# A change to a kernel

A Trainium2 kernel in raw Bass. Each change is traced through the code before it is run; then its result is given, and at the end why.

## The inputs

From the reference program:

~~~python
D_MODEL = 1024
BATCH = 1
SEQ = 512
DEPTH = 2
N_HEADS = 16
HEAD_DIM = 64
A_HEADS = 8
B_HEADS = 8
MOBA_BLOCK = 256
MOBA_TOPK = 3
MOBA_Q_CHUNK = 64
IDX_HEADS = 16
IDX_DIM = 64
DSA_TOPK_MAX = 256
DSA_Q_CHUNK = 128
DILATED_PATTERNS = ((128, 1), (512, 4), (2048, 16))
REL_BUCKETS = 32
REL_MAX_DIST = 128
D_FF = 2816
CONV_WIDTH = 3
RMS_EPS = 1e-6
DEPTH_2 = 1
CTX_LEN = 256
GRID_W = 64
BRANCH_WIDTH = 512
N_BRANCH = 3
A_KV_HEADS = 2
WINDOW = 128
B_KV_HEADS = 2
C_HEADS = 4
C_DK = 128
C_DV = 128
CHUNK = 64
BLOCK = 128
CONV_W = 3
ROPE_THETA = 10000.0
AXIS_ROPE_DIM = HEAD_DIM // 2
N_MOD = 6
EPS = 1e-6
NEG_BIG = -1e30
PROJ_SIZES = (A_HEADS * HEAD_DIM, A_KV_HEADS * HEAD_DIM, A_KV_HEADS * HEAD_DIM,
              B_HEADS * HEAD_DIM, B_KV_HEADS * HEAD_DIM, B_KV_HEADS * HEAD_DIM,
              C_HEADS * C_DK, C_HEADS * C_DK, C_HEADS * C_DK, C_HEADS * C_DV, C_HEADS * C_DV,
              N_BRANCH * D_MODEL)
PROJ_WIDTH = sum(PROJ_SIZES)
def setup_inputs(seed=0):
    out = dict(first_inputs(seed))
    for name, value in second_inputs(seed + 1).items():
        if name != "x":
            out[name + "_2"] = value
    return out
def setup_inputs(seed=0):
    import zlib
    import numpy as np
    out = dict(_drawn_inputs(seed))
    spreads = {}
    factors = {'idx_k_norm': 4.696,
     'attn_norm': 2.96,
     'final_norm': 2.809,
     'ctx_2': 4.4,
     'b_mod_2': 2.826,
     'norm_mix_2': 7.284,
     'norm_ffn_2': 9.971,
     'sink_a_2': 8.0,
     'qn_b_2': 8.0,
     'kn_b_2': 8.0,
     'gn_c_2': 8.0,
     'b_dw_2': 23.633}
    for name, (base, spread) in spreads.items():
        noise = np.random.default_rng([zlib.crc32(name.encode()), seed]).standard_normal(out[name].shape)
        drawn = base * np.exp(spread * noise) if base else spread * noise
        out[name] = jnp.asarray(drawn.astype(out[name].dtype))
    for name, factor in factors.items():
        out[name] = (out[name] * factor).astype(out[name].dtype)
    return out
~~~

## The kernel

This version passes the check below. Parts that the changes do not touch are left out, as marked.

~~~python
import math
from contextlib import ExitStack
import numpy as np
import concourse.bass as bass
from concourse import mybir
F = mybir.dt.float32
R = mybir.dt.float32r
U8 = mybir.dt.uint8
ALU = mybir.AluOpType
ACT = mybir.ActivationFunctionType
AX = mybir.AxisListType
S = 512
# ... lines 13 to 18 left out
BIG = 1e30
# ... lines 20 to 83 left out
    def up(self, step, by=1):
        self.n += by
        self.value[step] = self.n
        return self.sem, by
    def at(self, step):
        return self.sem, 0 if self.counting else self.value[step]
# ... lines 90 to 97 left out
        self.do, self.seen = do, {}
    def wait_ge(self, sem, value):
        if self.seen.get(id(sem), 0) < value:
            self.do.wait_ge(sem, value)
            self.seen[id(sem)] = value
# ... lines 103 to 106 left out
def build_in(nc, t, out, ctx):
# ... lines 108 to 125 left out
    psum = ctx.enter_context(nc.psum_tensor("psum", [128, 4096], F))
    ps = [psum[:, i * 1024:i * 1024 + 1024] for i in range(4)]
    bank = [psum[:, i * 512:i * 512 + 512] for i in range(8)]
# ... lines 129 to 132 left out
    def in_blocks(x):
        return x.rearrange("p (i n) -> p i n", n=128)
    def turned(x):
        return x.rearrange("p (i n) -> p i n", n=128)[:, :, ::-1]
# ... lines 137 to 156 left out
    den = sb("den", [128, 16, 4])
# ... lines 158 to 164 left out
    Sp = sb("Sp", [128, 2, S])
    Pr = sb("Pr", [128, 2, 2, S])
    PT = sb("PT", [128, 2, 4, S])
    mix_at = top[0]
    mixH = sb("mixH", [128, 8, S], R)
    mixL = sb("mixL", [128, 8, S], R)
    qT = sb("qT", [128, 3, S])
    kT = sb("kT", [128, 3, S])
    vR = sb("vR", [128, 3, 4, 128])
# ... lines 174 to 179 left out
    rl, wit = Pr, Sp[:, 0, :]
# ... lines 181 to 213 left out
    nothing = sb("nothing", [128, 1])
    top[0] = hc_at + 16384
    SP = sb("SP", [128, 2, 2, 769])
# ... lines 217 to 272 left out
        both = x[:, a:a + 2 * step].rearrange("p (u m) -> p u m", u=2)[:, :, 0:S]
# ... lines 274 to 280 left out
        both = PS[:, b_ - 1:b_ - 1 + 2 * 769].rearrange("p (u m) -> p u m", u=2)[:, :, 0:S:2 * b_]
# ... lines 282 to 296 left out
    ident = C("ident")
# ... lines 298 to 305 left out
    ev_a, ev_v = signal("ev_a"), signal("ev_v")
# ... lines 307 to 312 left out
    sc_mm, sc_rl, sc_acc, tk_s = signal("sc_mm"), signal("sc_rl"), signal("sc_acc"), signal("tk_s")
    vt_mm, vt_c = signal("vt_mm"), signal("vt_c")
    at_b = signal("at_b")
    at_s, at_bz, at_i, at_m, at_x, at_r, at_p, at_t, at_c, at_pv, at_fh, at_low = (
        signal("at_" + x) for x in ("s", "bz", "i", "m", "x", "r", "p", "t", "c", "pv", "fh", "low"))
    ah_p = signal("ah_p")
# ... lines 319 to 336 left out
    at = {u: n for n, u in enumerate(units)}
# ... lines 338 to 422 left out
    def ac_scale(ac, z, n, to=rs):
        ac.wait_ge(*tot.at(z))
        ac.wait_ge(*eps_s.at(0))
        ac.do.activation(to[:, :n], bank[7][:, :n], ACT.Ln, scale=1.0 / D,
                         bias=eps_t[:, 0:1]).then_inc(*rs_ln.up(z))
# ... lines 428 to 445 left out
        ins = pe.do.matmul(bank[7][:, tokens(t)], C("ones"), ssum[:, tokens(t)], start=True, stop=k == 7)
# ... lines 447 to 451 left out
    def ac_half_scale(ac, z, t):
        ac.wait_ge(*tot.at((z, t)))
        ac.wait_ge(*eps_s.at(0))
        ac.do.activation(rs[:, tokens(t)], bank[7][:, tokens(t)], ACT.Ln, scale=1.0 / D,
                         bias=eps_t[:, 0:1]).then_inc(*rs_ln.up((z, t)))
        ac.wait_ge(*rs_ln.at((z, t)))
        ac.do.activation(rs[:, tokens(t)], rs[:, tokens(t)], ACT.Exp, scale=-0.5).then_inc(*rs_s.up((z, t)))
# ... lines 459 to 478 left out
    def ve_half_tile(ve, key, n, m, t, scale):
# ... lines 480 to 482 left out
        ve.do.scalar_tensor_tensor(x_, bank[tile_banks[m, t]][:, tokens(t)], scale, x_, ALU.mult,
                                   ALU.add).then_inc(*x_s.up((key, m) if t else (key, m, 0)))
# ... lines 485 to 489 left out
    def ac_half_high(ac, k, t):
        ac.wait_ge(*hf_s.at(("ffn2", k, t)))
        ac.do.activation(hH[:, k, tokens(t)], hf[k % 2][:, tokens(t)], ACT.Identity,
                         bias=shift_f(k)).then_inc(*hh_s.up(("ffn2", k, t)))
    def ve_half_low(ve, k, t):
        ve.wait_ge(*hh_s.at(("ffn2", k, t)))
        ve.do.scalar_tensor_tensor(hL[:, k, tokens(t)], hf[k % 2][:, tokens(t)], shift_f(k),
                                   hH[:, k, tokens(t)].bitcast(F), ALU.add, ALU.subtract).then_inc(*hl_v.up(("ffn2", k, t)))
    def ac_gain(ac, z, k):
        ac.do.activation(hH[:, k, :], xt(k), ACT.Identity, scale=M(z, k, k + 1)).then_inc(*hh_s.up((z, k)))
# ... lines 500 to 503 left out
    def pe_factor(pe, layer):
        pe.wait_ge(*rs_s.at(f"attn{layer}"))
# ... lines 506 to 543 left out
    def ac_begin(ac):
        ac.wait_ge(*d_raw[0].at(0))
        ac.do.activation(flat_of(wHb, 0)[:, 0:512], flat_of(rawb, 0)[:, 0:512], ACT.Copy).then_inc(*half_hi.up(0))
        ac.do.activation(flat_of(wHb, 0)[:, 512:1024], flat_of(rawb, 0)[:, 512:1024], ACT.Copy).then_inc(*w_hi.up(0))
# ... lines 548 to 571 left out
    def ve_first_low(ve, high, low, a):
        ve.wait_ge(*high.at(0))
        ve.do.tensor_tensor(flat_of(wLb, 0)[:, a:a + 512], flat_of(rawb, 0)[:, a:a + 512],
                            flat_of(wHb, 0)[:, a:a + 512].bitcast(F), ALU.subtract).then_inc(*low.up(0))
    def ve_table(ve):
        ve.wait_ge(*tab.at(0))
        ve.wait_ge(*d_mrow.at(0))
        ve.do.tensor_tensor(mrow[:, 0:512], bank[4][0:32, :], mrow[:, 0:512], ALU.add).then_inc(*tab_v.up(0))
        ve.do.tensor_tensor(mrow[:, 512:TOEP], bank[5][0:32, 0:TOEP - 512], mrow[:, 512:TOEP],
                            ALU.add).then_inc(*tab_v.up(1))
    class Unit:
        def __init__(self, layer, u, name, index, kind, c, half=0):
            self.layer, self.u, self.n, self.kind, self.c, self.half = layer, u, at[name, index], kind, c, half
            self.name, self.index = name, index
            self.bank = bank[u] if name == "we" and u < 2 else bank[2 + u % 2]
            self.ticks = KTS[name]
    def layer_units(layer):
        names = [("we", 0, "ki", 0)] + [("we", 1 + c, "qi", c) for c in range(8)] if layer == 0 else []
        for p in range(8):
            for i, kind in enumerate("qkv"):
                names.append(("we", 9 + (p // 4) * 12 + 4 * i + p % 4, kind, p) if layer == 0 else
# ... lines 593 to 598 left out
    def evicted(x):
        if x.kind == "ki":
            return ev_v.at((x.n, "w"))
        if x.kind in ("q", "k") or x.kind == "qi" and x.c % 2 == 0:
            return ev_v.at(x.n)
        if x.kind == "v":
            return vt_c.at((x.layer, x.c))
        if x.kind == "wo":
            return x_s.at(((x.name, x.half), x.c))
        return ev_a.at(x.n)
    def layer_order(a):
        if a.layer == 1:
            out_ = [("ticks", 24)]
# ... lines 612 to 627 stand in the diff
                    next(ticks)
            elif what == "half":
# ... lines 630 to 635 stand in the diff
        for rest in (ticks, steps):
            for _ in rest:
                raise AssertionError("a layer's order is short")
    def pe_fill(pe, layer):
        def turn(x):
            pe.wait_ge(*ev_a.at(x.n))
            for i in range(4):
                ins = pe.do.transpose(x.bank[:, i * 128:i * 128 + 128], hf[x.c % 2][:, i * 128:i * 128 + 128], ident)
            ins.then_inc(*vt_mm.up((layer, x.c)))
        def mixed(half):
            def ready(k):
                pe.wait_ge(*at_low.at((attn[layer].key, 4 * half + k)))
            return lambda k: mixH[:, 4 * half + k, :], lambda k: mixL[:, 4 * half + k, :], ready
        for x in fill[layer]:
            if x.u >= (2 if layer else 4):
                pe.wait_ge(*evicted(fill[layer][x.u - 2]))
            elif layer == 1:
                pe.wait_ge(*up_s.at((0, 21, "g")))
            if x.kind == "wo":
                high, low, ready = mixed(x.half)
                part = (high, low, x.bank, ready)
            else:
                part = late_part(pe, x.bank) if x.kind == "qi" else h_part(pe, f"attn{layer}", x.bank)
            before_ = fill[layer][x.u - 1] if x.u else x
            for i, _ in enumerate(pe_steps(pe, x.n, [part], 1)):
                if i == 3 and before_.kind == "v":
                    turn(before_)
                if i == 1 and x.kind == "qi" and x.c == 1:
                    pe_first_norm(pe)
                if i == 3 and x.kind == "qi" and x.c == 2:
                    pe_factor(pe, 0)
                if i == 7 and x.kind == "qi" and x.c == 4:
                    pe_index_key(pe)
                if i == 1 and layer and x.u == 1:
                    pe_total(pe, "attn1", S)
                if i == 2 and layer and x.u == 2:
                    pe_factor(pe, 1)
                yield
    def ac_fill(ac, layer):
        def turn(x):
            ac.wait_ge(*vt_mm.at((layer, x.c)))
            if x.c >= 3:
                ac.wait_ge(*at_pv.at((attn[layer].key, x.c - 3)))
            ac.wait_ge(*rt_c.at(layer))
            for b in range(4):
                ins = ac.do.activation(vR[:, x.c % 3, b, :], x.bank[:, b * 128:b * 128 + 128], ACT.Identity,
                                       scale=rsT[:, b, 0:1])
            ins.then_inc(*vt_c.up((layer, x.c)))
        for x in fill[layer]:
            before_ = fill[layer][x.u - 1] if x.u else x
            for i in range(x.ticks):
                if i == 3 and before_.kind == "v":
                    turn(before_)
                if i < x.ticks - 1:
                    yield
            if x.kind == "qi":
                if x.c % 2:
                    ac.wait_ge(*gemm.at(x.n))
                    ac.do.activation(turned(qi(x.c)[:, late]), in_blocks(x.bank[:, late]), ACT.Copy).then_inc(*ev_a.up(x.n))
# ... lines 695 to 698 left out
            elif x.kind == "v":
# ... lines 700 to 702 left out
                elif x.c == 0 and layer == 0:
                    ac.wait_ge(*ev_v.at((at["we", 0], "w")))
                ac.do.activation(hf[x.c % 2][:], x.bank, ACT.Copy).then_inc(*ev_a.up(x.n))
# ... lines 706 to 715 left out
    def ve_fill(ve, layer):
        for x in fill[layer]:
            for i in range(x.ticks):
                if i == x.ticks // 2 and x.u:
                    ve_low(ve, fill[layer][x.u - 1].n + 3)
                if i < x.ticks - 1:
                    yield
            if x.kind == "qi":
                if x.c % 2 == 0:
                    ve.wait_ge(*gemm.at(x.n))
                    ve.do.tensor_copy(turned(qi(x.c)[:, late]), in_blocks(x.bank[:, late])).then_inc(*ev_v.up(x.n))
                if x.c == 1:
                    ve_index_factors(ve)
                elif x.c == 2:
                    ve_factor(ve, 0)
                elif x.c == 4:
                    ve_index_key(ve)
            elif x.kind in ("q", "k"):
# ... lines 734 to 740 stand in the diff
                    ve.do.scalar_tensor_tensor(turned(qT[:, x.c % 3, :]), in_blocks(x.bank), -0.125, in_blocks(rs[:]),
                                               ALU.mult, ALU.mult).then_inc(*ev_v.up(x.n))
                else:
                    ve.do.tensor_tensor(kT[:, x.c % 3, :], x.bank, rs[:], ALU.mult).then_inc(*ev_v.up(x.n))
                if layer and x.kind == "k" and x.u == 1:
                    ve_factor(ve, 1)
# ... lines 747 to 755 left out
    def sp_fill(sp, layer):
        for x in fill[layer]:
            for i in range(x.ticks):
                if i == x.ticks // 2 and x.u:
                    sp_raw(sp, fill[layer][x.u - 1].n + 6)
                if i < x.ticks - 1:
# ... lines 762 to 764 left out
            if x.kind == "qi" and x.c == 2:
                sp_table(sp)
            yield
    def qi(c):
        return (qiA, qiB)[c // 4][:, c % 4, :]
    def pe_index_key(pe):
        pe.wait_ge(*ik_sq.at(0))
        pe.do.matmul(bank[6], C("blk"), sq[0][:], start=True, stop=True).then_inc(*ik_mm.up(0))
        pe.wait_ge(*ev_v.at((at["we", 0], "t")))
        pe.wait_ge(*tab_v.at(1))
        for i in range(4):
            ins = pe.do.transpose(bank[5][:, i * 16:i * 16 + 16], wit[64:80, i * 128:i * 128 + 128],
                                  C("ident", 64, 80)[64:80, :])
        ins.then_inc(*ik_t.up(0))
    def ac_index_key(ac):
        ac.wait_ge(*ev_v.at((at["we", 0], "k2")))
# ... lines 781 to 783 left out
        ac.do.activation(ssum[:], bank[6], ACT.Ln, scale=1.0 / 64, bias=eps_t[:, 0:1]).then_inc(*ik_ln.up(0))
        ac.wait_ge(*ik_ln.at(0))
        ac.do.activation(ssum[:], ssum[:], ACT.Exp, scale=-0.5).then_inc(*ik_rs.up(0))
    def ve_index_factors(ve):
        ve_table(ve)
        k = at["we", 0]
        ve.wait_ge(*rs_s.at("attn0"))
        ve.wait_ge(*gemm.at(k))
        ve.do.tensor_tensor(kiT[0:64, :], bank[0][0:64, :], rs[0:64, :], ALU.mult).then_inc(*ev_v.up((k, "k")))
        ve.do.tensor_tensor(kiT[64:128, :], bank[0][0:64, :], rs[0:64, :], ALU.mult).then_inc(*ev_v.up((k, "k2")))
        ve.do.scalar_tensor_tensor(hf[0][64:80, :], bank[0][64:80, :], 0.25, rs[64:80, :], ALU.mult,
                                   ALU.mult).then_inc(*ev_v.up((k, "w")))
        ve.wait_ge(*ev_v.at((k, "w")))
        ve.do.tensor_tensor(turned(wit[64:80, :]), in_blocks(hf[0][64:80, :]), in_blocks(rs[64:80, :]),
                            ALU.mult).then_inc(*ev_v.up((k, "t")))
    def ve_index_key(ve):
        ve.wait_ge(*ik_rs.at(0))
        ve.wait_ge(*ev_v.at((at["we", 0], "k2")))
# ... lines 802 to 824 stand in the diff
        W = index_item(n)[2]
# ... lines 826 to 832 stand in the diff
        ve.wait_ge(*sc_rl.at(n))
        ve.wait_ge(*ik_w.at(0))
        for u in range(2):
            h = 2 * c + u
            w_ = wiR[:, i, h:h + 1]
# ... lines 838 to 844 stand in the diff
            ve.wait_ge(*sc_acc.at((n, 1)))
            ve.wait_ge(*d_cn.at(0))
            ve.do.tensor_tensor(sco[i][:, W - 128:W], sco[i][:, W - 128:W], C("causal"),
                                ALU.add).then_inc(*tk_s.up((i, "c")))
    def ve_keep(ve):
        for i in range(1, 4):
# ... lines 851 to 859 left out
            ve.do.tensor_scalar(sco[i][:], sco[i][:], -2e38, BIG, ALU.is_gt, ALU.mult).then_inc(*tk_s.up(i))
# ... lines 861 to 864 left out
    def wide_parts(s, u):
# ... lines 866 to 868 left out
        else:
            blocks = [b for b in (i - 1, i) if b >= 0] + [4, 5] + [b for b in (i + 1,) if b < 4]
            runs = [len(blocks[:blocks.index(4)]), 2] + [1] * (i < 3)
# ... lines 872 to 875 left out
        runs = [(u, r) for r in range(len(wide_parts(s, 0)[2])) for u in range(2)]
# ... lines 877 to 886 left out
    def pe_wide_turn(pe, s, n):
        k = wide_turns.index((s, n))
        if k >= 2:
            pe.wait_ge(*at_c.at(("wide", *wide_turns[k - 2])))
# ... lines 891 to 897 left out
    def pe_wide(pe):
        for s in range(wide_n + 2):
            if s < wide_n:
                g, c, i = wide_at(s)
                if s:
                    pe.wait_ge(*at_m.at(("wide", s - 1, 1)))
# ... lines 904 to 911 left out
                for u, r in wide_issue(s):
                    blocks, at0, runs = wide_parts(s, u)
                    n_, r0 = sum(runs[:r]), 64 * u
# ... lines 915 to 921 left out
                ins.then_inc(*at_s.up(("wide", s)))
            if s >= 2:
                q = s - 2
                g, c, i = wide_at(q)
                if i == 0 and q:
                    pe.wait_ge(*at_fh.at(("wide", q // 4 - 1)))
# ... lines 928 to 930 left out
                pe.wait_ge(*at_c.at(("wide", q, len(wide_groups(q)) - 1)))
                parts = [wide_parts(q, u)[0] for u in range(2)]
                nb = len(parts[0])
                for k in range(nb):
                    for u in range(2):
                        c0 = 64 * u
# ... lines 937 to 947 left out
    def ac_wide_turn(ac, s, n):
# ... lines 949 to 953 left out
        ac.do.activation(PU[:, 4 * n:4 * n + w_, :], bank[5 + k % 2][:, :128 * w_].rearrange("p (e n) -> p e n", n=128),
                         ACT.Copy).then_inc(*at_c.up(("wide", s, n)))
    def ac_wide(ac):
        for s in range(wide_n + 2):
            if s < wide_n:
                g, c, i = wide_at(s)
                lo, hi = g, 1 + wide_width(s)
                for u in range(2):
                    h = 8 * g + 2 * c + u
                    ac.wait_ge(*at_m.at(("wide", s, u)))
                    ac.do.activation(SP[:, s % 2, u, lo:hi], SP[:, s % 2, u, lo:hi], ACT.Exp, scale=-1.0,
                                     bias=mn[:, h:h + 1, i], accum_out=den[:, h:h + 1, i]).then_inc(*at_x.up(("wide", s, u)))
# ... lines 966 to 977 left out
            if s >= 2 and (s - 2) % 4 == 3:
# ... lines 979 to 984 left out
                ac.do.activation(mixed2[:, 4 * g + c, :], bank[7], ACT.Copy).then_inc(*at_fh.up(("wide", q // 4)))
            yield
    def ve_wide(ve):
        for s in range(wide_n + 2):
            if s < wide_n:
                g, c, i = wide_at(s)
                W = wide_width(s)
                ve.wait_ge(*at_s.at(("wide", s)))
# ... lines 993 to 997 left out
                for u in range(2):
# ... lines 999 to 1002 left out
                    bias = nothing[:, 0:1].to_broadcast([128, W]) if g else band[:, 128:640] if i == 0 else band[:, 0:W]
                    o = wide_parts(s, u)[1]
                    ve.do.tensor_tensor_reduce(SP[:, s % 2, u, 1:1 + W], psum[:, o:o + W], bias, 1.0, BIG if g else sink,
                                               ALU.add, ALU.min, mn[:, h:h + 1, i]).then_inc(*at_m.up(("wide", s, u)))
            yield
            if s < wide_n:
                g, c, i = wide_at(s)
                W = wide_width(s)
# ... lines 1011 to 1013 left out
                dcol = den[:, h:h + 2, i]
                ve.do.reciprocal(dcol, dcol).then_inc(*at_r.up(("wide", s)))
                ve.wait_ge(*at_r.at(("wide", s)))
                for u in range(2):
                    p_ = SP[:, s % 2, u, 1:1 + W]
                    ve.do.tensor_scalar(p_, p_, den[:, h + u:h + u + 1, i], None, ALU.mult).then_inc(*at_p.up(("wide", s, u)))
            elif s == wide_n:
                ve.wait_ge(*at_t.at(("wide", s - 2, 2)))
                ve_forget(ve, 0, 0)
            yield
    def beside(steps, more, late=0):
        for n, _ in enumerate(steps):
            for _ in range(3 if n < 2 else 1 if n < 32 or n < 63 and n % 2 == late else 2 if n >= 64 - late else 0):
                more()
# ... lines 1028 to 1062 stand in the diff
            if 1 <= s <= 32:
                q = s - 1
                pe.wait_ge(*at_p.at((a.key, q, 0)))
# ... lines 1066 to 1081 stand in the diff
                for u in range(2):
                    h = 2 * p + u
                    ac.wait_ge(*at_m.at((a.key, s, u)))
                    ac.do.activation(Pr[:, s % 2, u, :W], Sp[:, u, :W], ACT.Exp, scale=-1.0, bias=mn[:, h:h + 1, i],
                                     accum_out=den[:, h:h + 1, i]).then_inc(*at_x.up((a.key, s, u)))
# ... lines 1087 to 1127 stand in the diff
                ve.do.reciprocal(dcol, dcol).then_inc(*at_r.up((a.key, s)))
                ve.wait_ge(*at_r.at((a.key, s)))
                for u in range(1 if a.layer == 0 else 2):
                    h = 2 * p + u
                    p_ = Pr[:, s % 2, u, :128 * (i + 1)]
                    ve.do.tensor_scalar(p_, p_, den[:, h:h + 1, i], None, ALU.mult).then_inc(*at_p.up((a.key, s, u)))
            yield
# ... lines 1135 to 1141 stand in the diff
                s = 4 * (p - 2) + 3
                sp.wait_ge(*at_m.at((a.key, s, h % 2)))
                if is_masked(a, s):
                    sp.wait_ge(*at_bz.at((a.key, s, h % 2)))
            elif a.key == "E0":
                sp.wait_ge(*d_toep.at(0))
# ... lines 1148 to 1160 left out
    def ve_toeplitz(ve, a):
        def bias(h, i, s, u):
            if is_masked(a, s):
                ve.wait_ge(*at_bz.at((a.key, s, u)))
                return sq[u][:, :128 * (i + 1)]
            ve.wait_ge(*d_tm[h % 4].at((a.key, h)))
            return tm[h % 4][:, 384 - 128 * i:512]
        return bias
# ... lines 1169 to 1175 stand in the diff
                po.wait_ge(*d_tm[h % 4].at((a.key, h)))
                po.wait_ge(*tk_s.at(i))
                if k:
                    po.wait_ge(*at_m.at((a.key, steps[k - 1], u)))
                else:
                    po.wait_ge(*(ik_mm.at(0), tot.at("attn0"))[u])
                po.do.tensor_tensor(sq[u][:, :W], tm[h % 4][:, 384 - 128 * i:512], sco[i][:],
                                    ALU.add).then_inc(*at_bz.up((a.key, s, u)))
    def ac_last_total(ac, z):
        ac.wait_ge(*tot.at({"ffn0": "attn0", "attn1": "ffn0", "ffn1": "attn1", "ctx": "ffn1", "end1": "ctx",
                            "final": ("ffn2", 1)}[z]))
        if z == "ffn0":
            ac.wait_ge(*at_m.at(("E0", 31, 1)))
# ... lines 1189 to 1198 left out
    def ve_add(ve, key, m, b, n):
        ve.wait_ge(*gemm.at(n))
        ve.wait_ge(*x_before(key, m))
        ve.do.tensor_tensor(xt(m), b, xt(m), ALU.add).then_inc(*x_s.up((key, m)))
# ... lines 1203 to 1217 left out
    def ve_mods(ve, layer, these):
        for u in these:
            W_ = mbuf[u % 4]
            ve.wait_ge(*d_mod[u % 4].at(u))
            for r_ in range(mod_rows(u)):
# ... lines 1223 to 1226 left out
                ve.do.tensor_tensor_reduce(W_[:] if last else mjunk[:], W_[:], cbc[r_][:], 1.0, M("bmod", u, u + 1),
                                           ALU.mult, ALU.add, modT[:, u, r_:r_ + 1]).then_inc(*mo_v.up((u, r_)))
    def sp_mod(sp, u, start):
        if u % 24 >= 4:
            sp.wait_ge(*mod_last(u - 4))
        elif start is not None:
            start(sp)
        sp.do.dma_start(mbuf[u % 4][:], t["wmod"][u]).then_inc(*d_mod[u % 4].up(u, 16))
    def sp_mods(sp, layer, these):
        for u in these:
# ... lines 1237 to 1243 left out
    small = {0: ("cw0", "cb0"), 1: ("cw1", "cb1"), 2: ("dw2", "db2")}
    normed = {0: "ffn0", 1: "ffn1", 2: "ffn2"}
    onward = {0: "attn1", 1: "end1", 2: "final"}
    last_mix = (at["wo0", 15], at["wo1", 15], at["wout", 7])
    def ffn_free(lane, layer):
        if layer == 0:
# ... lines 1250 to 1256 stand in the diff
            lane.wait_ge(*at_low.at(("C1", 7)))
        else:
            lane.wait_ge(*gemm.at(at["wout", 7]))
            lane.wait_ge(*m_l.at(7))
            lane.wait_ge(*x_s.at(("wout", 7)))
    def pe_ffn(pe, layer):
        up, down, z = f"up{layer}", f"dn{layer}", normed[layer]
        if layer < 2:
            pe.wait_ge(*at_low.at((attn[layer].key, 7)))
        else:
            pe_first_units(pe)
        for half in range(2):
            for j in range(HALF):
                n = half * HALF + j
                for what, u, b in (("v", n, j % 2), ("g", 22 + n, 2 + j % 2)):
# ... lines 1272 to 1280 left out
                    elif what == "v":
                        pe.wait_ge(*at_m.at((attn[layer].key, 31, 1)))
# ... lines 1283 to 1289 left out
            for m in range(8):
# ... lines 1291 to 1296 left out
                else:
                    pe.wait_ge(*(x_s.at(("wout", (6, 7, 5)[m])) if layer == 2 else at_low.at((attn[layer].key, 7))))
                steps = pe_steps(pe, at[down, half * 8 + m], [(tiles(gH), tiles(gL), bank[4 + m % 3], ready)], 1)
                if m == 0:
                    first = steps
                if m < 2:
                    for _ in range(HALF - 1):
                        next(steps)
                if layer == 1 and half == 1 and m == 7:
                    for _ in range(HALF - 2):
                        next(steps)
# ... lines 1308 to 1351 left out
    def ac_ffn(ac, layer):
        up, down, z = f"up{layer}", f"dn{layer}", normed[layer]
# ... lines 1354 to 1370 left out
        for half in range(2):
            for j in range(HALF):
                n = half * HALF + j
                q = j % 2
                for what, u, b, dst in (("v", n, q, cv), ("g", 22 + n, 2 + q, cg_)):
# ... lines 1376 to 1387 left out
                    ac.do.activation(dst[q][:], bank[b] if layer == 2 else scaled[what][:], ACT.Identity, scale=M(cw, j0 * 44 + u, j0 * 44 + u + 1),
                                     bias=M(cb, u, u + 1)).then_inc(*cv_a.up((layer, n, what)))
# ... lines 1390 to 1396 left out
                ac.do.activation(gH[:, j, :], sg[q][:], ACT.Copy).then_inc(*gh_s.up((layer, n)))
# ... lines 1398 to 1409 left out
            for m in range(8):
# ... lines 1411 to 1418 left out
                if half == 1:
# ... lines 1420 to 1439 left out
                    if layer == 1 and m < 4:
                        ffn1_hidden_done(ac)
                        for k in (2 * m, 2 * m + 1):
                            ac.wait_ge(*hf_s.at(("ctx", k)))
                            ac.do.activation(hcH[:, k, :], hx[k % 2][:], ACT.Identity,
                                             bias=shift_c(k)).then_inc(*hh_s.up(("ctx", k)))
    def ve_ffn(ve, layer, scale=None):
        up, down, z = f"up{layer}", f"dn{layer}", normed[layer]
# ... lines 1448 to 1566 left out
        up, down = f"up{layer}", f"dn{layer}"
# ... lines 1568 to 1666 left out
        ac.do.activation(factor, b, ACT.Ln, scale=1.0 / 64, bias=eps_t[:, 0:1]).then_inc(*hn_ln.up(key))
# ... lines 1668 to 1670 left out
        ac.do.activation(factor, factor, ACT.Exp, scale=-0.5).then_inc(*hn_rs.up(key))
# ... lines 1672 to 1682 left out
        ins = pe.do.matmul(o, L[:, k, :], high(k), start=False, stop=k == kt - 1)
# ... lines 1684 to 1751 left out
        ac.do.activation(qtmp[c], bank[b], ACT.Copy, scale=(-0.125, 1.0)[g]).then_inc(*ev_a.up(n))
# ... lines 1753 to 1832 left out
        for key in ropes2:
# ... lines 1834 to 1909 left out
    def g_order():
        out_ = [("ticks", 0, 2), ("sc", 0, 0), ("fa", 0, 1), ("fb", 0, 0), ("ticks", 0, 2), ("fv", 0, 1), ("sc", 0, 1),
# ... lines 1912 to 1946 left out
        return bank[1] if gate_of[n] in (0, 2) else bank[0]
# ... lines 1948 to 1956 left out
        return ev_a.at(n if what in "qsg" else (n, "ctx"))
# ... lines 1958 to 1961 left out
        for n, what in fill_units(h):
# ... lines 1963 to 1983 left out
        for n, what in fill_units(h):
# ... lines 1985 to 2020 left out
        for n, what in fill_units(h):
# ... lines 2022 to 2029 left out
    def ticks(gens, make, lane, h, n):
# ... lines 2031 to 2115 left out
    def ac_to_end(ac, h, d):
# ... lines 2117 to 2122 left out
        for i in range(3):
            a = 128 * (i + d)
            last = a + (127, 0)[d]
            ins = ac.do.activation(kd[d][:, 128 * i:128 * i + 128], prefix(d, a, a + 128), ACT.Exp, scale=-1.0,
                                   bias=prefix(d, last, last + 1))
# ... lines 2128 to 2324 left out
    def po_recurrence(po):
        g_begin(po)
        for x in order_g:
# ... lines 2328 to 2336 left out
            elif what == "w" and d == 1:
# ... lines 2338 to 2340 left out
                po.do.tensor_tensor(x_at(h, 1)[:, 1, :], key(0, 0, S), key(1, 0, S), ALU.add).then_inc(*g_zi.up(h))
# ... lines 2342 to 2356 left out
    def pe_merge(pe):
# ... lines 2358 to 2372 left out
        steps = [pe_steps(pe, at["wout", m], [(tiles(mH), lambda k: mLs[k][:], bank[4 + m], lambda k: pe.wait_ge(*m_l.at(k)))], 1)
                 for m in range(2)]
        for one in steps:
            for _ in range(KD - 1):
                next(one)
        for one in steps:
# ... lines 2379 to 2387 left out
    def ac_merged(ac, m):
        ac.wait_ge(*m_p.at((m, 2)))
        ac.do.activation(mH[:, m, :], accs[m], ACT.Copy).then_inc(*m_h.up(m))
# ... lines 2391 to 2424 left out
    def ve_merge(ve):
# ... lines 2426 to 2448 left out
        for m in range(6):
# ... lines 2450 to 2452 left out
            ve.do.scalar_tensor_tensor(xt(m), bank[4 + m % 3], modT[:, 16 + m, 0:1], xt(m), ALU.mult,
                                       ALU.add).then_inc(*x_s.up(("wout", m)))
# ... lines 2455 to 2463 left out
    def po_merge(po):
        for n, (m, br) in enumerate(MERGE):
            if br:
# ... lines 2467 to 2469 left out
                po.do.tensor_tensor(accs[m], accs[m], tmp[n % 2][:], ALU.add).then_inc(*m_p.up((m, br)))
            if br == 2:
# ... lines 2472 to 2475 left out
                po.do.tensor_tensor(mLs[m][:], accs[m], mH[:, m, :].bitcast(F), ALU.subtract).then_inc(*m_l.up(m))
# ... lines 2477 to 2493 left out
                sp.do.dma_start(XT[:, 0:2, :], t["park"][:, 0:2, :]).then_inc(*d_back[0].up(0, 16))
        sp_units(sp, "wout", 0, 8)
    def shift_f(k):
        return modT[:, 24 + k, 0:1]
    def tensor_program(pe):
        pe.wait_ge(*warm_s.at(0))
# ... lines 2500 to 2506 stand in the diff
        pe_block2(pe)
        gens = {}
        beside(pe_wide(pe), lambda: ticks(gens, pe_heads, pe, 0, 1))
        pe_recurrence(pe, gens)
        pe_merge(pe)
        pe_ffn(pe, 2)
    def scalar_program(ac):
        ac.do.preload_act_table_set("natural_log_exp_and_others")
        ac_begin(ac)
        follow(E0, ac_fill(ac, 0), ac_pairs(ac, E0), lambda n: ac_index(ac, n))
        ac_ffn(ac, 0)
        ac_second(ac)
        follow(C1, ac_fill(ac, 1), ac_pairs(ac, C1))
# ... lines 2520 to 2522 left out
        beside(ac_wide(ac), lambda: ticks(gens, ac_heads, ac, 0, 1), 1)
# ... lines 2524 to 2527 left out
        for m in (6, 7):
            ac.wait_ge(*x_s.at((("dn2", 1), m)))
            ac_half_square(ac, "final", m, 1)
            for k in range(7) if m == 6 else (7,):
                ac.wait_ge(*sq_s.at(("final", k, 1) if k >= 6 else ("final", k)))
                x_ = xt(k)[:, tokens(1)]
                ac.do.activation(x_, x_, ACT.Copy, scale=M("final2", k, k + 1)).then_inc(*fin_g.up(k))
        ac_half_scale(ac, "final", 1)
    def vector_program(ve):
        ve_begin(ve)
        follow(E0, ve_fill(ve, 0), ve_pairs(ve, E0, ve_toeplitz(ve, E0)), lambda n: ve_index(ve, n), ve_keep(ve))
        ve_ffn(ve, 0)
        follow(C1, ve_fill(ve, 1), ve_pairs(ve, C1, ve_toeplitz(ve, C1)))
# ... lines 2541 to 2545 left out
        beside(ve_wide(ve), lambda: ticks(gens, ve_heads, ve, 0, 1), 1)
# ... lines 2547 to 2668 left out
def lay(i):
# ... lines 2670 to 2695 left out
    we = g["w_in_even"][0]
# ... lines 2697 to 2729 left out
~~~

## The check

Each version is built for the chip and then run in the instruction-level simulator with its race detector on. The run must end, and the outputs must be finite and agree with the reference within bounds. A version can fail by a data race, a semaphore race, a deadlock, NaN or inf, wrong values, a read of memory that it has not written, or a refusal by the build. The simulator fills memory that was never written with NaN and refuses most reads of bytes that still belong to an earlier tile.

## Change 1, to the kernel above

~~~diff
--- before.py
+++ after.py
@@ -612,16 +612,17 @@
             per = [(3, 3)] * 28 + [(2, 2)] * 6 + [(0, 0)]
             last = 8 + 32
         else:
-            out_ = [("ticks", 72)]
+            out_ = [("ticks", 54)]
             for n in range(24):
-                out_ += [("ticks", 1), ("index", n), ("ticks", 1)] + ([("keep", 1)] if n >= 8 else [])
-            per = [(3, 3)] * 24 + [(2, 1)] * 10 + [(0, 0)]
+                out_ += [("ticks", 1)] + ([("scores", n)] if n % 3 == 0 else [])
+                out_ += [("index", n), ("ticks", 1)] + ([("keep", 1)] if n >= 11 else [])
+            per = [(4, 3)] * 18 + [(3, 3)] * 6 + [(2, 1)] * 10 + [(0, 0)]
             last = 2 + 32
         for s, (n, m) in enumerate(per):
-            keep = [("keep", 3 if s % 4 == 0 else 2)] if a.layer == 0 and s < 16 else []
+            keep = [("keep", 3 if s % 2 == 0 else 2)] if a.layer == 0 and s < 16 else []
             out_ += [("half", s), ("ticks", n), ("half", s)] + keep + [("ticks", m)]
         return out_ + [("ticks", last)]
-    def follow(a, ticks, steps, index=None, keep=None):
+    def follow(a, ticks, steps, index=None, keep=None, scores=None):
         for what, n in layer_order(a):
             if what == "ticks":
                 for _ in range(n):
@@ -630,6 +631,9 @@
                 next(steps)
             elif what == "index" and index is not None:
                 index(n)
+            elif what == "scores" and scores is not None:
+                for i in range(n, n + 3):
+                    scores(i)
             elif what == "keep" and keep is not None:
                 for _ in range(n):
                     next(keep, None)
@@ -734,7 +738,7 @@
                 ve.wait_ge(*gemm.at(x.n))
                 ve.wait_ge(*rs_s.at(f"attn{layer}"))
                 if x.c >= 3:
-                    ve.wait_ge(*at_s.at((attn[layer].key, 4 * (x.c - 3) + 3)))
+                    ve.wait_ge(*at_s.at((attn[layer].key, 4 * (x.c - 3) + 2)))
                 elif layer and x.u == 0:
                     ffn0_done(ve)
                 if x.kind == "q":
@@ -802,23 +806,33 @@
         ve.do.scalar_tensor_tensor(kiT, kiT, M("idxk"), ssum[:], ALU.mult, ALU.mult).then_inc(*ik_k.up(0))
         ve.wait_ge(*ik_t.at(0))
         ve.do.tensor_copy(wiR[:].rearrange("p a b -> p (a b)"), bank[5][:, 0:64]).then_inc(*ik_w.up(0))
+    index_items = [(1, c) for c in range(7)] + [(2, 0), (2, 1), (2, 2), (1, 7)] + [(2, c) for c in range(3, 8)]
+    index_items += [(3, c) for c in range(8)]
+    def last_item(n):
+        i, c = index_items[n]
+        return max((m for m in range(n) if index_items[m][0] == i), default=None)
     def index_item(n):
-        i = 1 + n // 8
-        return i, n % 8, 128 * (i + 1)
+        i, c = index_items[n]
+        return i, c, 128 * (i + 1)
+    def index_bank(n):
+        return (4, 6, 0)[n % 3]
     def pe_index(pe, n):
         i, c, W = index_item(n)
         pe.wait_ge(*ik_k.at(0))
         pe.wait_ge(*(ev_v, ev_a)[c % 2].at(at["we", 1 + c]))
-        if n >= 2:
-            pe.wait_ge(*sc_rl.at(n - 2))
+        if n >= 3:
+            pe.wait_ge(*sc_rl.at(n - 3))
         elif n == 0:
             pe.wait_ge(*ik_w.at(0))
-        else:
+        elif n == 1:
             pe.wait_ge(*ik_ln.at(0))
             pe.wait_ge(*rt_c.at(0))
+        else:
+            pe.wait_ge(*ev_v.at((at["we", 0], "t")))
+            pe.wait_ge(*ev_v.at(at["we", 1]))
         for u in range(2):
             r0 = 64 * u
-            ins = pe.do.matmul(bank[4 + 2 * (n % 2) + u][:, :W], qi(c)[r0:r0 + 64, i * 128:i * 128 + 128],
+            ins = pe.do.matmul(bank[index_bank(n) + u][:, :W], qi(c)[r0:r0 + 64, i * 128:i * 128 + 128],
                                kiT[r0:r0 + 64, :W], start=True, stop=True)
         ins.then_inc(*sc_mm.up(n))
     def ac_index(ac, n):
@@ -826,7 +840,7 @@
         ac.wait_ge(*sc_mm.at(n))
         if n >= 2:
             ac.wait_ge(*sc_acc.at((n - 2, 1)))
-        ac.do.activation(rl[:, n % 2, :, :W], ps[2 + n % 2].rearrange("p (u n) -> p u n", u=2)[:, :, :W], ACT.Relu,
+        ac.do.activation(rl[:, n % 2, :, :W], ps[index_bank(n) // 2].rearrange("p (u n) -> p u n", u=2)[:, :, :W], ACT.Relu,
                          scale=0.125).then_inc(*sc_rl.up(n))
     def ve_index(ve, n):
         i, c, W = index_item(n)
@@ -838,7 +852,7 @@
             if h == 0:
                 ve.do.tensor_scalar(sco[i][:], rl[:, n % 2, u, :W], w_, None, ALU.mult).then_inc(*sc_acc.up((n, u)))
             else:
-                ve.wait_ge(*sc_acc.at((n, 0) if u else (n - 1, 1)))
+                ve.wait_ge(*sc_acc.at((n, 0) if u else (last_item(n), 1)))
                 ve.do.scalar_tensor_tensor(sco[i][:], rl[:, n % 2, u, :W], w_, sco[i][:], ALU.mult,
                                            ALU.add).then_inc(*sc_acc.up((n, u)))
         if c == 7:
@@ -1028,35 +1042,51 @@
     class Pairs:
         def __init__(self, key, layer):
             self.key, self.layer, self.n = key, layer, 32
+        def block_of(self, s):
+            return (3, 1, 2, 0)[s % 4]
+        def score_at(self, s, u):
+            i = self.block_of(s)
+            if i == 1:
+                return bank[(6, 5)[u]][:, :256]
+            return bank[u][:, 384:512] if i == 0 else bank[u][:, :128 * (i + 1)]
+        def turns_of(self, s):
+            n = self.block_of(s) + 1
+            return (bank[4][:, :256] if n == 1 else ps[2]).rearrange("p (u b n) -> p u b n", u=2, n=128)[:, :, 0:n, :]
         def end_of(self, s):
             return s // 4 if 0 <= s < 32 and s % 4 == 3 else None
     E0, C1 = Pairs("E0", 0), Pairs("C1", 1)
     attn = (E0, C1)
     def pe_pairs(pe, a):
         for s in range(35):
-            if s < 32:
-                p, i = s // 4, s % 4
-                W = 128 * (i + 1)
+            if s < 32 and s % 4 < 2:
+                p = s // 4
+                these = (s, s + 1) if s % 4 == 0 else (s + 1, s + 2)
                 if s == 0 and a.layer == 0:
                     pe.wait_ge(*sc_rl.at(23))
                 if s:
                     pe.wait_ge(*at_m.at((a.key, s - 1, 1)))
+                if s and s % 4 == 0:
+                    pe.wait_ge(*at_c.at((a.key, s - 2)))
                 pe.wait_ge(*ev_v.at(qkv(a.layer, "q", p).n))
                 pe.wait_ge(*ev_v.at(qkv(a.layer, "k", p).n))
-                for u in range(2):
-                    r0 = 64 * u
-                    ins = pe.do.matmul(bank[u][:, :W], qT[r0:r0 + 64, p % 3, i * 128:i * 128 + 128],
-                                       kT[r0:r0 + 64, p % 3, :W], start=True, stop=True)
-                ins.then_inc(*at_s.up((a.key, s)))
+                for q in these:
+                    i = a.block_of(q)
+                    for u in range(2):
+                        r0 = 64 * u
+                        ins = pe.do.matmul(a.score_at(q, u), qT[r0:r0 + 64, p % 3, i * 128:i * 128 + 128],
+                                           kT[r0:r0 + 64, p % 3, :128 * (i + 1)], start=True, stop=True)
+                    if q == these[0]:
+                        ins.then_inc(*at_s.up((a.key, q)))
+                ins.then_inc(*at_s.up((a.key, these[1])))
             if (p := a.end_of(s - 2)) is not None:
-                if p >= 2:
-                    pe.wait_ge(*at_low.at((a.key, p - 2)))
+                if p >= 1:
+                    pe.wait_ge(*at_low.at((a.key, p - 1)))
                 pe.wait_ge(*vt_c.at((a.layer, p)))
                 pe.wait_ge(*at_c.at((a.key, s - 2)))
                 for b in range(4):
                     for u in range(2):
                         c0 = 64 * u
-                        ins = pe.do.matmul(bank[6 + p % 2][c0:c0 + 64, 128 * b:], vR[:, p % 3, b, c0:c0 + 64],
+                        ins = pe.do.matmul(bank[7][c0:c0 + 64, 128 * b:], vR[:, p % 3, b, c0:c0 + 64],
                                            PT[:, u, b, 128 * b:], start=b == 0, stop=b == 3)
                 ins.then_inc(*at_pv.up((a.key, p)))
             yield
@@ -1066,16 +1096,17 @@
                 pe.wait_ge(*(ah_p if a.layer == 0 else at_p).at((a.key, q, 1)))
                 if q:
                     pe.wait_ge(*at_c.at((a.key, q - 1)))
+                if q % 4 == 0:
+                    pe.wait_ge(*at_m.at((a.key, q + 1, 1)))
                 for u in range(2):
-                    for b in range(q % 4 + 1):
-                        ins = pe.do.transpose(bank[4 + u][:, b * 128:b * 128 + 128],
-                                              Pr[:, q % 2, u, b * 128:b * 128 + 128], ident)
+                    for b in range(a.block_of(q) + 1):
+                        ins = pe.do.transpose(a.turns_of(q)[:, u, b, :], Pr[:, q % 2, u, b * 128:b * 128 + 128], ident)
                 ins.then_inc(*at_t.up((a.key, q)))
             yield
     def ac_pairs(ac, a):
         for s in range(35):
             if s < 32:
-                p, i = s // 4, s % 4
+                p, i = s // 4, a.block_of(s)
                 W = 128 * (i + 1)
                 if s >= 2:
                     ac.wait_ge(*at_t.at((a.key, s - 2)))
@@ -1087,41 +1118,41 @@
             yield
             if (p := a.end_of(s - 2)) is not None:
                 ac.wait_ge(*at_pv.at((a.key, p)))
-                ac.do.activation(in_blocks(mixH[:, p, :]), turned(bank[6 + p % 2]), ACT.Copy).then_inc(*at_fh.up((a.key, p)))
+                ac.do.activation(in_blocks(mixH[:, p, :]), turned(bank[7]), ACT.Copy).then_inc(*at_fh.up((a.key, p)))
             if 1 <= s <= 32:
                 q = s - 1
-                i = q % 4
+                i = a.block_of(q)
                 ac.wait_ge(*at_t.at((a.key, q)))
-                if i == 0 and q:
+                if q % 4 == 0 and q:
                     ac.wait_ge(*at_pv.at((a.key, q // 4 - 1)))
                 ac.do.activation(PT[:, :, 0:i + 1, i * 128:i * 128 + 128],
-                                 ps[2].rearrange("p (u b n) -> p u b n", u=2, b=4)[:, :, 0:i + 1, :],
-                                 ACT.Copy).then_inc(*at_c.up((a.key, q)))
+                                 a.turns_of(q), ACT.Copy).then_inc(*at_c.up((a.key, q)))
             if s < 32 and a.layer == 0:
-                p_ = Pr[:, s % 2, 1, :128 * (s % 4 + 1)]
+                i = a.block_of(s)
+                p_ = Pr[:, s % 2, 1, :128 * (i + 1)]
                 h = 2 * (s // 4) + 1
                 ac.wait_ge(*at_r.at((a.key, s)))
-                ac.do.activation(p_, p_, ACT.Identity, scale=den[:, h:h + 1, s % 4]).then_inc(*ah_p.up((a.key, s, 1)))
+                ac.do.activation(p_, p_, ACT.Identity, scale=den[:, h:h + 1, i]).then_inc(*ah_p.up((a.key, s, 1)))
             yield
     def ve_pairs(ve, a, bias):
         for s in range(35):
             if (p := a.end_of(s - 3)) is not None:
                 ve.wait_ge(*at_fh.at((a.key, p)))
-                ve.do.tensor_tensor(in_blocks(mixL[:, p, :]), turned(bank[6 + p % 2]), in_blocks(mixH[:, p, :]).bitcast(F),
+                ve.do.tensor_tensor(in_blocks(mixL[:, p, :]), turned(bank[7]), in_blocks(mixH[:, p, :]).bitcast(F),
                                     ALU.subtract).then_inc(*at_low.up((a.key, p)))
             if s < 32:
-                p, i = s // 4, s % 4
+                p, i = s // 4, a.block_of(s)
                 W = 128 * (i + 1)
                 ve.wait_ge(*at_s.at((a.key, s)))
                 for u in range(2):
                     h = 2 * p + u
                     if s:
                         ve.wait_ge(*at_x.at((a.key, s - 1, u)))
-                    ve.do.tensor_tensor_reduce(Sp[:, u, :W], bank[u][:, :W], bias(h, i, s, u), 1.0, BIG, ALU.add,
+                    ve.do.tensor_tensor_reduce(Sp[:, u, :W], a.score_at(s, u), bias(h, i, s, u), 1.0, BIG, ALU.add,
                                                ALU.min, mn[:, h:h + 1, i]).then_inc(*at_m.up((a.key, s, u)))
             yield
             if s < 32:
-                p, i = s // 4, s % 4
+                p, i = s // 4, a.block_of(s)
                 dcol = den[:, 2 * p:2 * p + 2, i]
                 ve.wait_ge(*at_x.at((a.key, s, 0)))
                 ve.wait_ge(*at_x.at((a.key, s, 1)))
@@ -1135,7 +1166,7 @@
     def rows_of(a):
         return 16 if a.key == "C1" else 0
     def is_masked(a, s):
-        return a.key == "E0" and s >= 16 and s % 4 > 0
+        return a.key == "E0" and s >= 16 and a.block_of(s) > 0
     def sp_toeplitz(sp, a, p):
         for h in (2 * p, 2 * p + 1):
             if p >= 2:
@@ -1169,7 +1200,7 @@
     def po_masked(po, a):
         steps = [s for s in range(32) if is_masked(a, s)]
         for k, s in enumerate(steps):
-            i = s % 4
+            i = a.block_of(s)
             W = 128 * (i + 1)
             for u in range(2):
                 h = 2 * (s // 4) + u
@@ -1250,7 +1281,7 @@
             lane.wait_ge(*gemm.at(at["wo0", 15]))
             lane.wait_ge(*at_pv.at(("E0", 7)))
             lane.wait_ge(*at_low.at(("E0", 7)))
-            lane.wait_ge(*at_bz.at(("E0", 31, 1)))
+            lane.wait_ge(*at_bz.at(("E0", 30, 1)))
         elif layer == 1:
             lane.wait_ge(*gemm.at(at["wo1", 15]))
             lane.wait_ge(*at_pv.at(("C1", 7)))
@@ -2500,7 +2531,7 @@
         for i in range(3):
             ins = pe.do.matmul(bank[7], ssum[:, 0:128], ssum[:], start=True, stop=True)
         ins.then_inc(*warm_p.up(0))
-        follow(E0, pe_fill(pe, 0), pe_pairs(pe, E0), lambda n: pe_index(pe, n))
+        follow(E0, pe_fill(pe, 0), pe_pairs(pe, E0), scores=lambda n: pe_index(pe, n))
         pe_ffn(pe, 0)
         follow(C1, pe_fill(pe, 1), pe_pairs(pe, C1))
         pe_ffn(pe, 1)
~~~

### Trace

1. Hunks in order.
- `layer_order`: layer 0 leads with 54 ticks, adds a `scores` entry every third index item, starts keep at n=11, and has new `per`.
- `follow`: a `scores` hook.
- `ve_fill`: the qT/kT slot wait moves from `at_s` +3 to +2.
- Index: new item list, `last_item`, three bank pairs (4,5), (6,7), (0,1).
- `ac_index`/`ve_index`: matching bank and chain wait.
- `Pairs`: blocks run 3,1,2,0. Scores use banks 0/1, or 6/5 for block 1. Turns use banks 4/5, or bank 4 alone for block 0.
- `pe_pairs`: scores go two steps at a time; the output is bank 7 only.
- `ac_pairs`, `ve_pairs`, `is_masked`, `po_masked`: use `block_of`.
- `ffn_free`: `at_bz` 30 replaces 31.
- Tensor program: passes `scores=`.

2. Tick totals. Layer 0: 54+48+18*7+6*6+10*3+34 = 328. Before: 72+48+24*6+30+34 = 328. `per` has 18+6+10+1 = 35 entries, matching 35 steps. The "order is short" assertion stays quiet.

3. Index list: 7+3+1+5+8 = 24 items. At n=10, item (1,7), `last_item` is 6. At n=11, item (2,3), it is 9. At n=7, item (2,0), h=0 starts with `tensor_scalar`, and u=1 waits for (7,0). Every sco chain keeps its order.

4. Are the qi tiles evicted in time? Tile c finishes at tick index 15+8c. Group n is issued after 55+2n ticks: group 0 needs c=2 (31 < 55), group 3 needs c=5 (55 < 61), group 6 needs c=6 (63 < 67), group 9 needs c=7 (71 < 73). `ve_index_key` comes at index 47, before 54. Item 3 waits for `sc_rl(0)`, item 5 for `sc_rl(2)`; ACT handles item 2 after 59 ticks, before PE's group at 61. No cycle appears.

5. Index banks. n=0 takes 4/5 behind `ik_w`, which VectorE raises after the table reads. n=1 takes 6/7 behind `ik_ln` and `rt_c`. n=2 takes 0/1: bank 0's last reader precedes `ev_v(...,"t")`, and bank 1 holds qi c=0, evicted under `ev_v.at(at["we", 1])`. Later items wait `sc_rl(n-3)`, the same pair's previous reader. ACT reads `ps[2]`, `ps[3]`, `ps[0]`, which match. `rl` keeps two slots behind `sc_acc(n-2,1)`.

6. Keep: block 1 ends at n=10 and keep starts after n=11; block 2 ends at n=15, with only five keep steps by then. Total before: 16+36 = 52. Now: 13+40 = 53. Step 16 is block 3 and needs `tk_s(3)`; every keep step stands before half 16 in VectorE order, so it is available.

7. First scores, s=0: q=0 into banks 0/1, q=1 into 6 and 5. Layer 0 waits `sc_rl(23)`. For layer 1, the FFN's down banks 4..6 are read by VectorE in the printed forms, and `ev_v` of q0/k0 comes after `ve_ffn(0)` on that engine. The factor bank for `rt_c` is not printed. However, `pe_index_key` writes bank 6 with no `rt_c` wait, which points away from bank 6.

8. Is bank 0/1 shared unsafely by q=2 and q=3? `at_s(2)` is raised before block 0's matmuls write `bank[u][:, 384:512]`, while VectorE then reads `bank[u][:, :384]`. The Trainium skill's PSUM page makes a PE write against a VectorE read of one bank × quadrant a collision, even at disjoint columns. `at_s(2)` alone does not separate them, so other edges must be sought.
- s=6 and every later s%4==2: VectorE first waits `at_fh(p)`. ACT raised it after `at_pv(p)`, and PE issued that PV in the same half after both score pairs. For p=0, PE s=5 does scores 6,7 and then PV 0. The Trainium skill states that matmuls complete in program order, so q=7 is finished.
- s=2, layer 0: no end exists. Scores 2,3 are issued after 109 ticks. The four ticks that follow are indices 109..112. Unit 13 (k, p=1) ends at index 111, where VectorE waits `gemm.at(x.n)`, an increment later than q=3 in PE order. VectorE takes it before half 2.
- s=2, layer 1: scores after 30 ticks; unit 3 (q1) ends at index 31, inside ticks 30..32. The same wait orders it.
So the collision is closed in all cases.

9. qT/kT slots: q=4p+3 still reads the slot after `at_s(4p+2)`. The refill also waits for its own gemm. In layer 0 that ends at 151+24p, and the scores are issued at 109+28p; for p=4, 247 against 221. Layer 1: 79+24p against 30+24p. The gemm increment follows q=4p+3 in PE order, so the slot is free.

10. Bank 5 alternates between turns and block-1 scores. Scores at s=4 wait `at_c(2)`, the last ACT read of bank 5; q=3's turn is in `bank[4][:, :256]` only. Turn q=4 waits `at_m(5,1)`, whose scores were issued at s=4; VectorE needs only `at_x(4)`, and ACT reaches that after `at_t(2)`. No cycle. Bank 6 is rewritten after `at_m(s-1,1)`. Rewriting 0/1 at s=1 waits `at_m(0,1)`, and at s=4 `at_m(3,1)`.

11. Turn shapes: 256 columns give u=2, b=1; 1024 give b=4, cut to n. PT receives `0:i+1`, same shape. The two u parts of block 0 sit in bank 4, which ACT reads after `at_t`. PT reuse waits `at_pv` when q%4==0, and PV p waits `at_c(4p+3)`.

12. Bank 7: PV p waits `at_low(p-1)`, done at VectorE s=4p+2, ahead of PE s=4p+5. PV 0 follows `vt_c(0)`, which itself follows `rt_c`; index readers are past by `sc_rl(23)`. V refill 7 at index 267 waits `at_pv(4)`, issued at s=21, tick 246.

13. Masked steps become 16,17,18,20,...,30, so `at_bz(30,1)` is the last key. SP reloads tm after `at_m(4(p-2)+3)`, block 0; VectorE had already met `at_bz` of the step before, so GpSimd's tm reads are over. `sp_toeplitz` waits for `at_bz` only behind `is_masked(a, s)`, which is false for block 0, so it names no old `at_bz` key.

14. Tail: scores 28,29 then 30,31; PV 7 at s=33. wo half 0 starts at tick 264 (s=24) and needs `at_low(3)` from s=18; half 1 starts at 296, past all the steps. `den`, `mn` and the widths all use the block index.

15. Forecast: no fault is found in the printed lines. The riskiest new access is block 0's write into the bank VectorE reads for block 2, closed by `ve.wait_ge(*at_fh.at((a.key, p)))` later on and by the gemm waits for s=2. Residual risk lies in unseen waits, so a pass is expected.

Verdict before the run: it passes the check (chance of passing: 82 in 100).

### Result

The version passed the check.

## Why change 1 passed

A near version failed with a data race:

~~~text
PsumBankConflict: PSUM bank conflict (core 0): PE WRITE(psum) and the earlier PE WRITE(psum) both use PSUM bank 6, partitions 0-31, and nothing orders them: the earlier instruction is PE instruction #430 and engine PE is only synchronized with PE instructions through #412. PSUM collision: two Tensor Engine matmuls from different row tiles (stationary operands at SBUF partitions 0 and 64, tiling mode 64x128) write the same PSUM bank quadrant (partitions 0-127 and 0-127) without ordering. The PE array runs different row tiles of one tiling mode concurrently; on trn2 this is NRT error 1004 (PSUM_COLLISION) at 4 or more fp32 columns per matmul and silently wrong sums at 1-2 columns.
[cut]
~~~

From that version to this one (the hunks that bear on the fault; 3 others are left out):

~~~diff
--- before.py
+++ after.py
@@ -1043,6 +1048,9 @@
             i = self.block_of(s)
             if i == 1:
-                return bank[6][:, 256 * u:256 * u + 256]
+                return bank[(6, 5)[u]][:, :256]
             return bank[u][:, 384:512] if i == 0 else bank[u][:, :128 * (i + 1)]
+        def turns_of(self, s):
+            n = self.block_of(s) + 1
+            return (bank[4][:, :256] if n == 1 else ps[2]).rearrange("p (u b n) -> p u b n", u=2, n=128)[:, :, 0:n, :]
         def end_of(self, s):
             return s // 4 if 0 <= s < 32 and s % 4 == 3 else None
@@ -1058,4 +1066,6 @@
                 if s:
                     pe.wait_ge(*at_m.at((a.key, s - 1, 1)))
+                if s and s % 4 == 0:
+                    pe.wait_ge(*at_c.at((a.key, s - 2)))
                 pe.wait_ge(*ev_v.at(qkv(a.layer, "q", p).n))
                 pe.wait_ge(*ev_v.at(qkv(a.layer, "k", p).n))
@@ -1087,8 +1097,9 @@
                 if q:
                     pe.wait_ge(*at_c.at((a.key, q - 1)))
+                if q % 4 == 0:
+                    pe.wait_ge(*at_m.at((a.key, q + 1, 1)))
                 for u in range(2):
                     for b in range(a.block_of(q) + 1):
-                        ins = pe.do.transpose(bank[4 + u][:, b * 128:b * 128 + 128],
-                                              Pr[:, q % 2, u, b * 128:b * 128 + 128], ident)
+                        ins = pe.do.transpose(a.turns_of(q)[:, u, b, :], Pr[:, q % 2, u, b * 128:b * 128 + 128], ident)
                 ins.then_inc(*at_t.up((a.key, q)))
             yield
@@ -1116,6 +1127,5 @@
                     ac.wait_ge(*at_pv.at((a.key, q // 4 - 1)))
                 ac.do.activation(PT[:, :, 0:i + 1, i * 128:i * 128 + 128],
-                                 ps[2].rearrange("p (u b n) -> p u b n", u=2, b=4)[:, :, 0:i + 1, :],
-                                 ACT.Copy).then_inc(*at_c.up((a.key, q)))
+                                 a.turns_of(q), ACT.Copy).then_inc(*at_c.up((a.key, q)))
             if s < 32 and a.layer == 0:
                 i = a.block_of(s)
~~~

The most fragile place is the score pair of each step. For `u` 0 and 1 the matmuls read `qT` and `kT` at `r0 = 64 * u`, so they are different row tiles, and no wait stands between them. The message states the rule: two row tiles of one tiling mode writing one PSUM bank quadrant without ordering collide. The Trainium skill's PSUM page agrees, and disjoint columns do not help.

The near version returned `bank[6][:, 256 * u:256 * u + 256]` for block 1, which is one bank for both tiles. Its message names bank 6 and stationary operands at partitions 0 and 64. The pair is likely the first block-1 scores, since the message gives only instruction #430.

This version returns `bank[(6, 5)[u]][:, :256]`. Block 0 stays safe because `bank[u][:, 384:512]` still gives each row tile its own bank.

Bank 5 also holds turned probabilities, so two waits were added. `at_c.at((a.key, s - 2))` lets ScalarE finish reading before the scores land. `at_m.at((a.key, q + 1, 1))` lets VectorE finish before the next turn. `turns_of` keeps block 0's turn in bank 4, so the turn of step 3 does not touch bank 5 when the next scores arrive. Those transposes read all 128 partitions, so they are not two row tiles.

On a chip. No chip run of this version is shown, and a pass in the simulator leaves that open.

The trace in hindsight. The forecast was right. Steps 8 and 10 did most of the work: bank 0/1 between block 2 and block 0, and bank 5 between turns and scores. Tick totals (328), keep steps (53), the 109 and 30 tick issue points and the 151+24p refill all recount.

The gap is the near version's fault. No step asks whether `u` 0 and `u` 1, being row tiles at 0 and 64, write different banks. Step 11 notes both `u` parts in bank 4 without testing row tiles; full-height transposes make it harmless.

Step 7 partly guessed the factor bank ("points away from bank 6"). Steps 6 and 13 rested on left-out lines of `ve_keep` and `sp_toeplitz`. The pass settles these two for the simulator only.

To carry over. When matmuls of one tiling mode with stationary operands at partitions 0 and 64 write the same partitions without ordering and are moved to new PSUM places, check that the two row tiles get different banks, not merely different columns. Then check each newly shared bank for waits in both directions.
